# A change to a kernel

A Trainium2 kernel in Tile for eight cores. Each change is traced through the code before it is run; then its result is given, and at the end why.

## The inputs

From the reference program:

~~~python
D_MODEL = 1024
BATCH = 1
SEQ = 1024
DEPTH = 1
CHUNK = 64
Q_BLOCK = 128
MEM_LEN = 256
POOL_WIDTH = D_MODEL
POOL_WINDOWS = (2, 4, 8, 16)
POOL_GROUPS = len(POOL_WINDOWS)
POOL_GROUP_DIM = POOL_WIDTH // POOL_GROUPS
DIFF_HEADS = 8
DIFF_HEAD_DIM = 64
DIFF_WIDTH = DIFF_HEADS * 2 * DIFF_HEAD_DIM
LAMBDA_INIT_BASE = 0.8
LAMBDA_INIT_AMP = 0.6
LAMBDA_INIT_RATE = 0.3
REL_BUCKETS = 32
REL_MAX_DIST = 128
CROSS_HEADS = 4
CROSS_HEAD_DIM = D_MODEL // CROSS_HEADS
D_FF = 4 * D_MODEL
IN_WIDTH = POOL_WIDTH + 3 * DIFF_WIDTH
EPS = 1e-6
NEG_INF = -1e30
kernel_name = "hybrid_pool_diffattn_gated_encoder"
_drawn_inputs = setup_float32
def setup_float32(seed: int = 0) -> dict:
    key = jax.random.key(0)
    ks = jax.random.split(key, 32)
    f32 = jnp.float32
    def nrm(k, shape, fan_in):
        return jax.random.normal(k, shape, f32) * (fan_in ** -0.5)
    def gain(k, shape):
        return 1.0 + 0.05 * jax.random.normal(k, shape, f32)
    L = DEPTH
    return {
        "x": jax.random.normal(ks[0], (BATCH, SEQ, D_MODEL), f32),
        "mem": jax.random.normal(ks[1], (BATCH, MEM_LEN, D_MODEL), f32),
        "norm_mix_g": gain(ks[2], (L, D_MODEL)),
        "w_in": nrm(ks[3], (L, D_MODEL, IN_WIDTH), D_MODEL),
        "w_pool_group": nrm(ks[4], (L, POOL_GROUPS, POOL_GROUP_DIM, POOL_GROUP_DIM), POOL_GROUP_DIM),
        "pool_scale": gain(ks[5], (L, POOL_WIDTH)),
        "w_a_proj": nrm(ks[6], (L, POOL_WIDTH, D_MODEL), POOL_WIDTH),
        "lambda_q1": 0.1 * jax.random.normal(ks[7], (L, DIFF_HEAD_DIM), f32),
        "lambda_k1": 0.1 * jax.random.normal(ks[8], (L, DIFF_HEAD_DIM), f32),
        "lambda_q2": 0.1 * jax.random.normal(ks[9], (L, DIFF_HEAD_DIM), f32),
        "lambda_k2": 0.1 * jax.random.normal(ks[10], (L, DIFF_HEAD_DIM), f32),
        "subln_g": gain(ks[11], (L, 2 * DIFF_HEAD_DIM)),
        "rel_bias": 0.1 * jax.random.normal(ks[12], (REL_BUCKETS, DIFF_HEADS), f32),
        "w_b_proj": nrm(ks[13], (L, DIFF_WIDTH, D_MODEL), DIFF_WIDTH),
        "w_gate": nrm(ks[14], (L, D_MODEL, 2 * D_MODEL), D_MODEL),
        "b_gate": 0.01 * jax.random.normal(ks[15], (L, 2 * D_MODEL), f32),
        "w_out": nrm(ks[16], (L, D_MODEL, D_MODEL), D_MODEL),
        "norm_cross_g": gain(ks[17], (L, D_MODEL)),
        "norm_mem_g": gain(ks[18], (L, D_MODEL)),
        "w_cq": nrm(ks[19], (L, D_MODEL, D_MODEL), D_MODEL),
        "w_ckv": nrm(ks[20], (L, D_MODEL, 2 * D_MODEL), D_MODEL),
        "w_co": nrm(ks[21], (L, D_MODEL, D_MODEL), D_MODEL),
        "norm_mlp_g": gain(ks[22], (L, D_MODEL)),
        "w_ff1": nrm(ks[23], (L, D_MODEL, D_FF), D_MODEL),
        "w_ff2": nrm(ks[24], (L, D_FF, D_MODEL), D_FF),
        "final_norm_g": gain(ks[25], (D_MODEL,)),
    }
def setup_float32(seed=0):
    import zlib
    import numpy as np
    out = dict(_drawn_inputs(seed))
    spreads = {}
    factors = {'lambda_k1': 200.0,
     'lambda_q2': 8.0,
     'lambda_k2': 8.0,
     'subln_g': 2.698,
     'b_gate': 8.0,
     'norm_cross_g': 8.0,
     'norm_mem_g': 8.0,
     'lambda_q1': 64.0,
     'norm_mlp_g': 6.488}
    for name, (base, spread) in spreads.items():
        noise = np.random.default_rng([zlib.crc32(name.encode()), seed]).standard_normal(out[name].shape)
        drawn = base * np.exp(spread * noise) if base else spread * noise
        out[name] = __import__('jax').numpy.asarray(drawn.astype(out[name].dtype))
    for name, factor in factors.items():
        out[name] = (out[name] * factor).astype(out[name].dtype)
    return out
def setup_inputs():
    return {k: jnp.asarray(v).astype(jnp.bfloat16) for k, v in setup_float32(0).items()}
~~~

## The kernel

This version passes the check below.

~~~python
import numpy as np
import concourse.bass as bass
from concourse import mybir
from concourse.replica_groups import get_cc_xor_peer_info
AX = ("core_a", "core_b", "hbm")
BF = mybir.dt.bfloat16
F16 = mybir.dt.float16
F32 = mybir.dt.float32
AF = mybir.ActivationFunctionType
ALU = mybir.AluOpType
XAX = mybir.AxisListType.X
EPS = 1e-6
def input_shard_spec():
    return {
        "x": (None, AX, None),
        "w_gate": (None, None, AX),
        "b_gate": (None, AX),
        "rel_bias": (None, AX),
        "mem": (None, "hbm", None),
        "w_cq": (None, None, ("core_a", "core_b")),
        "w_co": (None, ("core_a", "core_b"), None),
        "w_ff1": (None, None, "hbm"),
        "w_ff2": (None, "hbm", None),
    }
def _bucket(rel):
    edges = [(1, 1), (2, 2), (3, 3), (4, 4), (5, 5), (6, 6), (7, 7), (8, 8), (12, 9), (16, 10),
             (23, 11), (32, 12), (46, 13), (64, 14), (91, 15)]
    n, b = abs(rel), 0
    for lo, v in edges:
        if n >= lo:
            b = v
    return b + (16 if rel > 0 else 0)
def _onehot():
    oh = np.zeros((32, 512), np.float32)
    for j in range(383):
        oh[_bucket(j - 255), j] += 1.0
        oh[15, j] -= 1.0
    return oh
def _pool_mats():
    m = np.zeros((8, 128, 384), np.float32)
    for c in range(8):
        w = (2, 4, 8, 16)[c // 2]
        for t in range(128):
            for d in range(w):
                s = t - d
                if s >= 0:
                    m[c, s, t] += 1.0 / w
                    m[c, s, 128 + t] += 1.0 / min(t + 1, w)
                else:
                    m[c, s + 128, 256 + t] += 1.0 / w
            m[c, t, t] -= 1.0
            m[c, t, 128 + t] -= 1.0
    return m.reshape(1024, 384)
def kernel(tc, ins, outs):
    nc = tc.nc
    out = outs[0]
    V, S, T, P, SP = nc.vector, nc.scalar, nc.tensor, nc.gpsimd, nc.sync
    groups = [list(range(8))]
    oh_c = nc.inline_tensor(_onehot(), name="oh_c")
    pm_c = nc.inline_tensor(_pool_mats(), name="pm_c")
    id_c = nc.inline_tensor(np.eye(128, dtype=np.float32), name="id_c")
    pid = nc.partition_id()
    x = ins["x"]
    w_in = ins["w_in"]
    def bcast(ap2d, n, parts=128):
        return bass.AP(ap2d.tensor, ap2d.offset, [[0, parts], [1, n]])
    def act(o, i, f=AF.Copy, **k):
        return S.activation(o, i, f, **k)
    def powr(o, ms, eps):
        act(o, ms, AF.Ln, bias=eps)
        act(o, o, AF.Exp, scale=-0.5)
    from contextlib import ExitStack
    es = ExitStack()
    with es:
        es.enter_context(tc.manual_schedule(engines={mybir.EngineType.SP}))
        W = es.enter_context(tc.sbuf_pool(name="W", bufs=6))
        K = es.enter_context(tc.sbuf_pool(name="K", bufs=1))
        dram = es.enter_context(tc.tile_pool(name="dram", bufs=1, space=bass.MemoryType.DRAM))
        S.preload_act_table_set("natural_log_exp_and_others")
        ident = K.tile([128, 128], F16, name="ident")
        identb = K.tile([128, 128], BF, name="identb")
        P.dma_start(ident[:], id_c[:, :])
        P.dma_start(identb[:], id_c[:, :])
        onesb = K.tile([128, 128], BF, name="onesb")
        V.memset(onesb[:], 1.0)
        epsc = K.tile([128, 1], F32, name="epsc")
        V.memset(epsc[:], EPS)
        rows = K.tile([64, 128], BF, name="rows")
        gT = K.tile([128, 64], F32, name="gT")
        xoT = K.tile([128, 8, 128], BF, name="xoT")
        poolA = K.tile([128, 8, 128], F16, name="poolA")
        gateA = K.tile([128, 16, 128], F16, name="gateA")
        oA = K.tile([128, 8, 128], F16, name="oA")
        gfB = K.tile([128, 1024], BF, name="gfB")
        pg = K.tile([128, 8, 256], BF, name="pg")
        tT = K.tile([128, 8, 128], F16, name="tT")
        ya = K.tile([128, 8, 128], F16, name="ya")
        xT = W.tile([128, 8, 8, 128], F16, name="xT", tag="W")
        wa = W.tile([128, 8, 1024], BF, name="wa", tag="W")
        wb = W.tile([128, 8, 1024], BF, name="wb", tag="W")
        wo = W.tile([128, 8, 1024], BF, name="wo", tag="W")
        Ga = W.tile([128, 8, 8, 128], F16, name="Ga", tag="W")
        Va = W.tile([128, 8, 1024], F16, name="Va", tag="W")
        psS = es.enter_context(tc.psum_pool(name="psS", bufs=1))
        def mmt(shape=(128, 512), dt=F32):
            return psS.tile(list(shape), dt, name="mm", tag="mm", bufs=2)
        def dense_T(w, rhs, h):
            pt = mmt((128, 4, 128))
            for j in range(4):
                c0 = (h * 4 + j) * 128
                for d in range(8):
                    T.matmul(pt[:, j, :], lhsT=w[:, d, c0:c0 + 128], rhs=rhs[:, d, :], start=(d == 0), stop=(d == 7))
            return pt
        def load_ff1(j):
            SP.dma_start(f1[j][:], ins["w_ff1"][0, :, j * 1024:(j + 1) * 1024].rearrange("(t p) c -> p t c", p=128))
        with tc.sbuf_pool(name="A", bufs=1) as A:
            wst = A.tile([128, 4, 8, 128], BF, name="wst")
            wg = A.tile([128, 8, 256], BF, name="wg")
            wc = A.tile([128, 8, 768], BF, name="wc")
            wco = A.tile([128, 2, 1024], BF, name="wco")
            wcqT = A.tile([128, 2, 1024], BF, name="wcqT")
            xo = A.tile([128, 1024], BF, name="xo")
            mem = A.tile([128, 1024], BF, name="mem")
            xoN = A.tile([128, 8, 128], F16, name="xoN", tag="t1")
            mnT = A.tile([128, 8, 128], F16, name="mnT", tag="t2")
            ckT = A.tile([128, 2, 128], F16, name="ckT")
            cvT = A.tile([128, 2, 128], F16, name="cvT")
            Gr = A.tile([128, 8, 128], F16, name="Gr")
            Vr = A.tile([128, 1024], F16, name="Vr")
            pm = A.tile([128, 384], F16, name="pm")
            Bm = A.tile([128, 256], BF, name="Bm")
            qT = A.tile([128, 1024], F16, name="qT")
            kT = A.tile([128, 1024], F16, name="kT")
            vu = A.tile([128, 8, 256], F16, name="vu")
            gateT = A.tile([128, 8, 2, 128], F16, name="gateT")
            oS = A.tile([128, 8, 128], F16, name="oS")
            oSS = A.tile([128, 8], F32, name="oSS")
            ccs = ExitStack()
            cc = ccs.enter_context(tc.collective(replica_groups=groups, sems=6,
                                  shared_outs=[xT[:], poolA[:], gateA[:], oA[:], Ga[:], Va[:]]))
            def wslice(c):
                return w_in[0, :, bass.ds(pid * 128 + ((1, 2, 3, 0)[c] * 1024), 128)].rearrange("(t p) c -> p t c", p=128)
            def row_load(eng, i, nm):
                eng.dma_start(rows[i * 8:(i + 1) * 8, :], ins[nm][0, :].rearrange("(t p) -> t p", p=128))
            row_load(S, 0, "norm_mix_g")
            row_load(S, 3, "norm_mem_g")
            row_load(S, 2, "norm_cross_g")
            S.dma_start(rows[40:42, :], ins["b_gate"][0, :].rearrange("(t p) -> t p", p=128))
            S.dma_start(rows[42:43, :], ins["subln_g"][0:1, :])
            relb = A.tile([32, 1], BF, name="relb")
            P.dma_start(relb[:], ins["rel_bias"][:, :])
            ohs = A.tile([32, 512], BF, name="ohs")
            P.dma_start(ohs[:], oh_c[:, :])
            row_load(P, 1, "pool_scale")
            row_load(P, 4, "norm_mlp_g")
            SP.dma_start(xo[:], x[0])
            SP.dma_start(mem[:], ins["mem"][0])
            hh = pid // 2
            SP.dma_start(wc[:, :, 0:256], ins["w_ckv"][0, :, bass.ds(hh * 256, 256)].rearrange("(t p) c -> p t c", p=128))
            SP.dma_start(wc[:, :, 256:512], ins["w_ckv"][0, :, bass.ds(hh * 256 + 1024, 256)].rearrange("(t p) c -> p t c", p=128))
            for c in (0, 1):
                SP.dma_start(wst[:, c], wslice(c))
            def tok_norm(src, dstT, gcol, jk, name):
                ss = A.tile([128, 2], F32, name=name + "s")
                V.scalar_tensor_tensor(jk, src[:], 1.0 / 1024, src[:], ALU.mult, ALU.mult, accum_out=ss[:, 0:1])
                powr(ss[:, 1:2], ss[:, 0:1], epsc[:, 0:1])
                xn = A.tile([128, 1024], F16, name="xn", bufs=2)
                V.tensor_scalar(xn[:], src[:], ss[:, 1:2], None, ALU.mult)
                for h in range(2):
                    pt = mmt((128, 4, 128), F16)
                    for d in range(4):
                        T.transpose(pt[:, d, :], xn[:, (h * 4 + d) * 128:(h * 4 + d + 1) * 128], ident[:])
                    V.tensor_tensor(dstT[:, h * 4:(h + 1) * 4, :], pt[:], gT[:, gcol + h * 4:gcol + h * 4 + 4].unsqueeze(2).to_broadcast([128, 4, 128]), ALU.mult)
            rp = psS.tile([128, 64], BF, name="rp", tag="po")
            T.transpose(rp[:, 0:43], rows[0:43, :], identb[0:43, 0:43])
            V.tensor_copy(gT[:, 0:43], rp[:, 0:43])
            V.tensor_scalar(gT[:, 16:24], gT[:, 16:24], 1.0 / 16.0, None, ALU.mult)
            V.tensor_scalar(gT[:, 42:43], gT[:, 42:43], 0.8, None, ALU.mult)
            tok_norm(xo, xoN, 0, wcqT[:, 0, :], "x")
            inc = cc.remote_dma_broadcast_einops(xT[:].rearrange("p r t f -> p r (t f)"), xoN[:].rearrange("p t f -> p (t f)"),
                                                 remote_sem=cc.sems[5], repeat="R p f -> S p R f")
            with tc.issue_after(cc.last_trigger.ins):
                P.memset(wc[0:1, 0, 512:513], 0.0)
            cc.wait_inc(cc.sems[5], inc, acquire=[xT[:]])
            SP.dma_start(gfB[:], bcast(ins["final_norm_g"][:], 1024))
            for c in (2, 3):
                SP.dma_start(wst[:, c], wslice(c))
            SP.dma_start(wc[:, :, 512:768], ins["w_cq"][0].rearrange("(t p) c -> p t c", p=128))
            SP.dma_start(wco[:], ins["w_co"][0].rearrange("(t p) c -> p t c", p=128))
            SP.dma_start(wg[:], ins["w_gate"][0].rearrange("(t p) c -> p t c", p=128))
            SP.dma_start(pg[:], ins["w_pool_group"][0].rearrange("g (t p) c -> p (g t) c", p=128))
            for w_, nm in ((wa, "w_a_proj"), (wb, "w_b_proj"), (wo, "w_out")):
                SP.dma_start(w_[:], ins[nm][0].rearrange("(t p) c -> p t c", p=128))
            f1 = [W.tile([128, 8, 1024], BF, name="f1_0", tag="W")]
            load_ff1(0)
            fp = psS.tile([128, 512], F32, name="fp", tag="po")
            rbB = A.tile([32, 128], BF, name="rbB")
            V.tensor_copy(rbB[:], relb[:, 0:1].to_broadcast([32, 128]))
            T.matmul(fp[:], lhsT=rbB[:], rhs=ohs[:], start=True, stop=True)
            Fs = A.tile([128, 512], BF, name="Fs")
            V.tensor_copy(Fs[:], fp[:])
            fd = dram.tile([128, 512], BF, name="fd")
            P.dma_start(fd[:], Fs[:])
            fda = fd[:]
            P.dma_start(Bm[:], bass.AP(fda.tensor, fda.offset + 127, [[511, 128], [1, 256]]))
            V.memset(Bm[0:64, 192:256], -1e30)
            P.dma_start(pm[:], pm_c[bass.ds(pid * 128, 128), :])
            lv = A.tile([128, 4, 64], BF, name="lv")
            for i, nm in enumerate(("lambda_q1", "lambda_k1", "lambda_q2", "lambda_k2")):
                P.dma_start(lv[:, i, :], bcast(ins[nm][0:1, :], 64))
            tok_norm(mem, mnT, 24, wcqT[:, 1, :], "m")
            def ckv_fill():
                pc = mmt((128, 4, 128))
                for e in range(4):
                    for d in range(8):
                        T.matmul(pc[:, e, :], lhsT=wc[:, d, e * 128:(e + 1) * 128], rhs=mnT[:, d, :], start=(d == 0), stop=(d == 7))
                act(ckT[:], pc[:, 0:2, :])
                act(cvT[:], pc[:, 2:4, :])
            def wcq_fill():
                for e in range(2):
                    pt = mmt((128, 1024), BF)
                    for d in range(8):
                        T.transpose(pt[:, d * 128:(d + 1) * 128], wc[:, d, 512 + e * 128:512 + (e + 1) * 128], identb[:])
                    act(wcqT[:, e, :], pt[:])
            def G_fill():
                for h in range(2):
                    pgm = mmt((128, 4, 128))
                    for d in range(4):
                        for e in range(2):
                            dd = h * 4 + d
                            T.matmul(pgm[:, d, :], lhsT=wcqT[:, e, dd * 128:(dd + 1) * 128], rhs=ckT[:, e, :], start=(e == 0), stop=(e == 1))
                    V.tensor_tensor(Gr[:, h * 4:(h + 1) * 4, :], pgm[:], gT[:, 16 + h * 4:20 + h * 4].unsqueeze(2).to_broadcast([128, 4, 128]), ALU.mult)
            def V_fill():
                for n in range(2):
                    pvm = mmt()
                    for e in range(2):
                        T.matmul(pvm[:], lhsT=cvT[:, e, :], rhs=wco[:, e, n * 512:(n + 1) * 512], start=(e == 0), stop=(e == 1))
                    act(Vr[:, n * 512:(n + 1) * 512], pvm[:])
            def G_send():
                inc = cc.remote_dma_broadcast_einops(Ga[:].rearrange("p r t f -> p r (t f)"), Gr[:].rearrange("p t f -> p (t f)"),
                                                     remote_sem=cc.sems[2], repeat="R p f -> S p R f")
                cc.wait_inc(cc.sems[2], inc, acquire=[Ga[:]])
            def V_send():
                inc = cc.remote_dma_broadcast_einops(Va[:], Vr[:], remote_sem=cc.sems[3], repeat="R p f -> S p R f")
                cc.wait_inc(cc.sems[3], inc, acquire=[Va[:]])
            ckv_fill()
            wcq_fill()
            G_fill()
            V_fill()
            def xo_fill():
                for h in range(2):
                    pt = mmt((128, 4, 128), BF)
                    for d in range(4):
                        T.transpose(pt[:, d, :], xo[:, (h * 4 + d) * 128:(h * 4 + d + 1) * 128], identb[:])
                    act(xoT[:, h * 4:(h + 1) * 4, :], pt[:])
            for hf in (1, 0):
                for c in range(2):
                    pq = mmt()
                    for d in range(8):
                        T.matmul(pq[:].rearrange("p (a b) -> p a b", a=4), lhsT=wst[:, c, d, :], rhs=xT[:, hf * 4:(hf + 1) * 4, d, :], start=(d == 0), stop=(d == 7))
                    if c == 0:
                        act(qT[:, hf * 512:(hf + 1) * 512], pq[:], scale=0.125)
                    else:
                        V.tensor_copy(kT[:, hf * 512:(hf + 1) * 512], pq[:])
            ls = A.tile([128, 8], F32, name="ls")
            lj = A.tile([128, 64], F32, name="lj")
            for i in range(2):
                V.tensor_tensor(lj[:], lv[:, 2 * i, :], lv[:, 2 * i + 1, :], ALU.mult)
                V.tensor_reduce(ls[:, i:i + 1], lj[:], XAX, ALU.add)
            act(ls[:, 2:4], ls[:, 0:2], AF.Exp)
            V.tensor_tensor(ls[:, 4:5], ls[:, 2:3], ls[:, 3:4], ALU.subtract)
            V.tensor_scalar(ls[:, 4:5], ls[:, 4:5], 0.2, None, ALU.add)
            V.scalar_tensor_tensor(ls[:, 5:6], ls[:, 4:5], -1.0, ls[:, 4:5], ALU.mult, ALU.max)
            V.tensor_scalar(ls[:, 5:6], ls[:, 5:6], 1.0, None, ALU.max)
            kap = A.tile([128, 4], F32, name="kap")
            V.reciprocal(kap[:, 0:1], ls[:, 5:6])
            V.scalar_tensor_tensor(kap[:, 1:2], ls[:, 4:5], -1.0, kap[:, 0:1], ALU.mult, ALU.mult)
            V.scalar_tensor_tensor(kap[:, 2:3], kap[:, 0:1], EPS, kap[:, 0:1], ALU.mult, ALU.mult)
            def vu_fill(t):
                pv = mmt((128, 2, 256))
                for j in range(2):
                    for d in range(8):
                        T.matmul(pv[:, j, :].rearrange("p (a c) -> p a c", a=2), lhsT=xT[:, t + j, d, :], rhs=wst[:, 2:4, d, :],
                                 start=(d == 0), stop=(d == 7))
                (act if t % 4 == 0 else V.tensor_copy)(vu[:, t:t + 2, :], pv[:])
            def pool_fill():
                for h in range(2):
                    pp = mmt((128, 4, 128))
                    for j in range(4):
                        i = h * 4 + j
                        T.matmul(pp[:, j, :], lhsT=vu[:, i, 128:256], rhs=pm[:, 128:256] if i == 0 else pm[:, 0:128], start=True, stop=(i == 0))
                        if i:
                            T.matmul(pp[:, j, :], lhsT=vu[:, i - 1, 128:256], rhs=pm[:, 256:384], start=False, stop=True)
                    act(poolT[:, h * 4:(h + 1) * 4, :], pp[:])
                inc = cc.remote_dma_broadcast_einops(poolA[:], poolT[:], remote_sem=cc.sems[0], rearrange="R p S f -> S p R f")
                cc.wait_inc(cc.sems[0], inc, acquire=[poolA[:]])
            def gate_fill(j, hf):
                pgt = mmt()
                for d in range(8):
                    T.matmul(pgt[:].rearrange("p (a b) -> p a b", a=4), lhsT=wg[:, d, j * 128:(j + 1) * 128], rhs=xT[:, hf * 4:(hf + 1) * 4, d, :], start=(d == 0), stop=(d == 7))
                th = A.tile([128, 512], F32, name="th", bufs=2)
                V.tensor_scalar(th[:], pgt[:], gT[:, 40 + j:41 + j], -80.0, ALU.add, ALU.max)
                act(th[:], th[:], AF.Exp, scale=-1.0)
                act(th[:], th[:], AF.Ln, bias=1.0)
                act(gateT[:, hf * 4:(hf + 1) * 4, j, :], th[:].rearrange("p (a b) -> p a b", a=4), AF.Exp, scale=-1.0)
            def gate_send():
                inc = cc.remote_dma_broadcast_einops(
                    gateA[:].rearrange("p (r j) f -> p r (j f)", j=2), gateT[:].rearrange("p s j f -> p s (j f)"),
                    remote_sem=cc.sems[1], rearrange="R p S f -> S p R f")
                cc.wait_inc(cc.sems[1], inc, acquire=[gateA[:]])
            st = {}
            poolT = A.tile([128, 8, 128], F16, name="poolT", tag="t2")
            oT = A.tile([128, 8, 128], F16, name="oT", tag="t1")
            def scores(i):
                L = 128 * (i + 1)
                mx = A.tile([128, 2], F32, name="mx", bufs=2)
                sm = A.tile([128, 2], F32, name="sm", bufs=2)
                ps_ = []
                for m in range(2):
                    sp = psS.tile([128, 1024], F32, name="sp", tag="sp", bufs=2)
                    lo = m * 64
                    b0 = max(0, L - 256)
                    for c0 in range(0, L, 512):
                        c1 = min(L, c0 + 512)
                        T.matmul(sp[:, c0:c1], lhsT=qT[lo:lo + 64, i * 128:(i + 1) * 128], rhs=kT[lo:lo + 64, c0:c1], start=True, stop=(c1 <= b0))
                    for blk in range(b0, L, 128):
                        o0 = 256 - (L - blk)
                        last = blk + 128 == L or (blk + 128) % 512 == 0
                        T.matmul(sp[:, blk:blk + 128], lhsT=identb[:], rhs=Bm[:, o0:o0 + 128], start=False, stop=last)
                    V.tensor_reduce(mx[:, m:m + 1], sp[:, 0:L], XAX, ALU.max, negate=True)
                    pp = A.tile([128, 1024], F16, name=f"p{m}", bufs=2)
                    act(pp[:, 0:L], sp[:, 0:L], AF.Exp, bias=mx[:, m:m + 1], accum_out=sm[:, m:m + 1])
                    ps_.append(pp)
                st[i] = (ps_, sm)
            def combine(i):
                L = 128 * (i + 1)
                pm_, sm = st[i]
                wv = A.tile([128, 2], F32, name="wv", bufs=2)
                V.reciprocal(wv[:], sm[:, 0:2])
                V.tensor_tensor(wv[:], wv[:], kap[:, 0:2], ALU.mult)
                aa = A.tile([128, 1024], F16, name="aa", bufs=2)
                V.tensor_scalar(pm_[1][:, 0:L], pm_[1][:, 0:L], wv[:, 1:2], None, ALU.mult)
                V.scalar_tensor_tensor(aa[:, 0:L], pm_[0][:, 0:L], wv[:, 0:1], pm_[1][:, 0:L], ALU.mult, ALU.add)
                at = psS.tile([128, 1024], F16, name="at", tag="at")
                for j in range(i + 1):
                    T.transpose(at[:, j * 128:(j + 1) * 128], aa[:, j * 128:(j + 1) * 128], ident[:])
                aT = A.tile([128, 1024], F16, name="aT", bufs=2)
                (act if i % 2 else V.tensor_copy)(aT[:, 0:L], at[:, 0:L])
                po = psS.tile([128, 512], F32, name="po", tag="po")
                for j in range(i + 1):
                    T.matmul(po[:, 0:128], lhsT=aT[:, j * 128:(j + 1) * 128], rhs=vu[:, j, 0:128], start=(j == 0), stop=(j == i))
                act(oS[:, i, :], po[:, 0:128], AF.Square, scale=128.0 ** -0.5, accum_out=oSS[:, i:i + 1])
                V.tensor_copy(oS[:, i, :], po[:, 0:128])
            def finish(lo):
                powr(oSS[:, lo:lo + 4], oSS[:, lo:lo + 4], kap[:, 2:3])
                on = A.tile([128, 4, 128], F16, name="on")
                V.tensor_tensor(on[:], oS[:, lo:lo + 4, :], oSS[:, lo:lo + 4].unsqueeze(2).to_broadcast([128, 4, 128]), ALU.mult)
                pt = mmt((128, 4, 128), F16)
                for j in range(4):
                    T.transpose(pt[:, j, :], on[:, j, :], ident[:])
                act(oT[:, lo:lo + 4, :], pt[:], scale=gT[:, 42:43])
            def group_fill():
                for h in range(2):
                    pt = mmt((128, 4, 128))
                    for j in range(4):
                        ct = h * 4 + j
                        g, dc = ct // 2, ct % 2
                        for c in range(2):
                            T.matmul(pt[:, j, :], lhsT=pg[:, 2 * g + c, dc * 128:(dc + 1) * 128], rhs=poolA[:, 2 * g + c, :], start=(c == 0), stop=(c == 1))
                    V.tensor_tensor(tT[:, h * 4:(h + 1) * 4, :], pt[:], gT[:, 8 + h * 4:12 + h * 4].unsqueeze(2).to_broadcast([128, 4, 128]), ALU.mult)
            def ya_fill(h):
                pt = dense_T(wa, tT, h)
                V.tensor_tensor(ya[:, h * 4:(h + 1) * 4, :], pt[:], gateA[:, h * 4:(h + 1) * 4, :], ALU.mult)
            scores(7)
            for t in range(0, 8, 2):
                vu_fill(t)
            scores(6)
            combine(7)
            pool_fill()
            scores(5)
            combine(6)
            gate_fill(0, 0)
            gate_fill(0, 1)
            scores(4)
            combine(5)
            gate_fill(1, 0)
            gate_fill(1, 1)
            gate_send()
            scores(3)
            combine(4)
            G_send()
            V_send()
            finish(4)
            group_fill()
            scores(2)
            combine(3)
            xo_fill()
            scores(1)
            combine(2)
            ya_fill(0)
            scores(0)
            combine(1)
            ya_fill(1)
            combine(0)
            finish(0)
            inc = cc.remote_dma_broadcast_einops(oA[:], oT[:], remote_sem=cc.sems[4], rearrange="R p S f -> S p R f")
            f1.append(W.tile([128, 8, 1024], BF, name="f1_1", tag="W"))
            with tc.issue_after(cc.last_trigger.ins):
                P.memset(f1[1][0:1, 0, 0:1], 0.0)
            load_ff1(1)
            cc.wait_inc(cc.sems[4], inc, acquire=[oA[:]])
            ccs.close()
        with tc.sbuf_pool(name="B", bufs=1, reuse_waits="tile") as B:
            hnm = B.tile([128, 1024], F16, name="hnm")
            frec = B.tile([128, 1024], F16, name="frec")
            oall = B.tile([128, 8, 1024], BF, name="oall")
            P.memset(oall[:], 0.0)
            cc2 = es.enter_context(tc.collective(replica_groups=groups, sems=3, shared_outs=[hnm[:], frec[:], oall[:]]))
            def to_mate(dst, src, sem):
                for arm in tc.SwitchCoreId([mybir.EngineType.Pool], n=128):
                    p = get_cc_xor_peer_info(arm.logical, 1)
                    cc2.remote_dma(dst, src, remote_sem=sem, pid=p.peer_pid, routing_id=p.peer_routing_id, dma_engine_mask=p.peer_dma_mask)
                    n = bin(p.peer_dma_mask).count("1")
                cc2.wait_inc(sem, n, acquire=[dst])
            f2 = []
            def load_ff2(j):
                t = W.tile([128, 8, 1024], BF, name=f"f2_{j}", tag="W")
                SP.dma_start(t[:], ins["w_ff2"][0, j * 1024:(j + 1) * 1024, :].rearrange("(t p) c -> p t c", p=128))
                f2.append(t)
            mT = B.tile([128, 8, 128], F16, name="mT")
            mt = B.tile([128, 8, 128], F32, name="mt")
            for h in range(2):
                pt = dense_T(wb, oA, h)
                sl = slice(h * 4, (h + 1) * 4)
                V.tensor_tensor(mt[:, sl, :], pt[:], gateA[:, 8 + h * 4:12 + h * 4, :], ALU.mult)
                V.tensor_tensor(mT[:, sl, :], mt[:, sl, :], ya[:, sl, :], ALU.add)
            load_ff2(0)
            def norm_T(hT, name, gcol=None):
                sq = B.tile([128, 8, 128], BF, name=name + "sq", tag="sq")
                hn = B.tile([128, 8, 128], F16, name=name)
                rb = B.tile([128, 128], F32, name=name + "rb", tag="rb")
                ps = psS.tile([128, 512], F32, name="ps", tag="po")
                for h in range(2):
                    act(sq[:, h * 4:(h + 1) * 4, :], hT[:, h * 4:(h + 1) * 4, :], AF.Square)
                for d in range(8):
                    T.matmul(ps[:, 0:128], lhsT=onesb[:], rhs=sq[:, d, :], start=(d == 0), stop=(d == 7))
                act(rb[:], ps[:, 0:128], AF.Ln, scale=1.0 / 1024, bias=epsc[:, 0:1])
                act(rb[:], rb[:], AF.Exp, scale=-0.5)
                for d in range(8):
                    if gcol is None:
                        V.tensor_tensor(hn[:, d, :], hT[:, d, :], rb[:], ALU.mult)
                    else:
                        V.scalar_tensor_tensor(hn[:, d, :], hT[:, d, :], gT[:, gcol + d:gcol + d + 1], rb[:], ALU.mult, ALU.mult)
                return hn
            h1 = B.tile([128, 8, 128], F32, name="h1")
            for h in range(2):
                pt = dense_T(wo, mT, h)
                V.tensor_tensor(h1[:, h * 4:(h + 1) * 4, :], pt[:], xoT[:, h * 4:(h + 1) * 4, :], ALU.add)
            load_ff2(1)
            hn1 = norm_T(h1, "hn1")
            sc = psS.tile([128, 1024], F32, name="sp", tag="sp", bufs=2)
            for n in range(2):
                for d in range(8):
                    T.matmul(sc[:, n * 512:(n + 1) * 512].rearrange("p (r f) -> p r f", r=4), lhsT=hn1[:, d, :], rhs=Ga[:, n * 4:(n + 1) * 4, d, :], start=(d == 0), stop=(d == 7))
            cmx = B.tile([128, 4], F32, name="cmx")
            csm = B.tile([128, 4], F32, name="csm")
            cp = B.tile([128, 1024], F16, name="cp")
            pT = B.tile([128, 8, 128], F16, name="pT")
            V.tensor_reduce(cmx[:], sc[:].rearrange("p (h m) -> p h m", h=4), XAX, ALU.max)
            V.tensor_scalar(cmx[:], cmx[:], -1.0, None, ALU.mult)
            for h in range(4):
                act(cp[:, h * 256:(h + 1) * 256], sc[:, h * 256:(h + 1) * 256], AF.Exp, bias=cmx[:, h:h + 1], accum_out=csm[:, h:h + 1])
            V.reciprocal(csm[:], csm[:])
            for h in range(4):
                V.tensor_scalar(cp[:, h * 256:(h + 1) * 256], cp[:, h * 256:(h + 1) * 256], csm[:, h:h + 1], None, ALU.mult)
            for h in range(2):
                pt = mmt((128, 4, 128), F16)
                for j in range(4):
                    T.transpose(pt[:, j, :], cp[:, (h * 4 + j) * 128:(h * 4 + j + 1) * 128], ident[:])
                act(pT[:, h * 4:(h + 1) * 4, :], pt[:])
            h2 = B.tile([128, 8, 128], F32, name="h2")
            h2h = B.tile([128, 8, 128], F16, name="h2h")
            for h in range(2):
                pt = dense_T(Va, pT, h)
                sl = slice(h * 4, (h + 1) * 4)
                V.tensor_tensor(h2[:, sl, :], pt[:], h1[:, sl, :], ALU.add)
            V.tensor_copy(h2h[:], h2[:])
            hn2 = norm_T(h2, "hn2", 32)
            to_mate(hnm[:], hn2[:].rearrange("p t f -> p (t f)"), cc2.sems[0])
            fT = B.tile([128, 2, 16, 128], BF, name="fT")
            fo = [psS.tile([128, 1024], F32, name="sp", tag="sp", bufs=2) for _ in range(2)]
            def ff1(who, rhs):
                for b in range(4):
                    pt = mmt((128, 4, 128))
                    w = f1[b // 2]
                    for j in range(4):
                        c0 = ((b % 2) * 4 + j) * 128
                        for d in range(8):
                            T.matmul(pt[:, j, :], lhsT=w[:, d, c0:c0 + 128], rhs=rhs[:, d * 128:(d + 1) * 128], start=(d == 0), stop=(d == 7))
                    rl = B.tile([128, 4, 128], BF, name="rl", bufs=2)
                    act(rl[:], pt[:], AF.Relu)
                    V.tensor_tensor(fT[:, who, b * 4:(b + 1) * 4, :], rl[:], rl[:], ALU.mult)
            def ff2(who, k0, k1, start, stop):
                for n in range(2):
                    for k in range(k0, k1):
                        T.matmul(fo[who][:, n * 512:(n + 1) * 512], lhsT=fT[:, who, k, :], rhs=f2[k // 8][:, k % 8, n * 512:(n + 1) * 512],
                                 start=(start and k == k0), stop=(stop and k == k1 - 1))
            ff1(0, hn2[:].rearrange("p t f -> p (t f)"))
            ff1(1, hnm[:])
            ff2(0, 0, 4, True, False)
            ff2(1, 0, 16, True, True)
            fpart = B.tile([128, 1024], F16, name="fpart")
            act(fpart[:, 0:512], fo[1][:, 0:512])
            V.tensor_copy(fpart[:, 512:1024], fo[1][:, 512:1024])
            to_mate(frec[:], fpart[:], cc2.sems[1])
            for n in range(2):
                for d in range(4):
                    c0 = (n * 4 + d) * 128
                    T.matmul(fo[0][:, c0:c0 + 128], lhsT=h2h[:, n * 4 + d, :], rhs=ident[:], start=False, stop=False)
            ff2(0, 4, 16, False, False)
            for n in range(2):
                T.matmul(fo[0][:, n * 512:(n + 1) * 512], lhsT=ident[:], rhs=frec[:, n * 512:(n + 1) * 512], start=False, stop=True)
            fs = B.tile([128, 4], F32, name="fs")
            fj = B.tile([128, 1024], BF, name="fj", tag="sq")
            for n in range(2):
                act(fj[:, n * 512:(n + 1) * 512], fo[0][:, n * 512:(n + 1) * 512], AF.Square, scale=1.0 / 32, accum_out=fs[:, n:n + 1])
            V.tensor_tensor(fs[:, 2:3], fs[:, 0:1], fs[:, 1:2], ALU.add)
            act(fs[:, 3:4], fs[:, 2:3], AF.Ln, bias=epsc[:, 0:1])
            act(fs[:, 3:4], fs[:, 3:4], AF.Exp, scale=-0.5)
            ob = B.tile([128, 1024], BF, name="ob")
            V.scalar_tensor_tensor(ob[:], fo[0][:], fs[:, 3:4], gfB[:], ALU.mult, ALU.mult)
            for arm in tc.SwitchCoreId([mybir.EngineType.Pool], n=128):
                r = arm.logical % 8
                if r:
                    p = get_cc_xor_peer_info(arm.logical, r)
                    cc2.remote_dma(oall[:, r, :], ob[:], remote_sem=cc2.sems[2], pid=p.peer_pid, routing_id=p.peer_routing_id, dma_engine_mask=p.peer_dma_mask)
                else:
                    P.tensor_copy(oall[:, 0, :], ob[:])
                    tot = sum(bin(get_cc_xor_peer_info(arm.logical + q, q).peer_dma_mask).count("1") for q in range(1, 8))
                    cc2.wait_inc(cc2.sems[2], tot, acquire=[oall[:]])
            SP.dma_start(out=out[0].rearrange("(r p) f -> p r f", p=128), in_=oall[:])
~~~

## The check

Each version is built for the chip and then run in the instruction-level simulator with its race detector on. The run must end, and the outputs must be finite and agree with the reference within bounds. A version can fail by a data race, a semaphore race, a deadlock, NaN or inf, wrong values, a read of memory that it has not written, or a refusal by the build. The simulator fills memory that was never written with NaN and refuses most reads of bytes that still belong to an earlier tile. Tile gives a tile its slot at its first write; tiles of one tag take their slots in the order in which the code first writes them, while other ready work may be reordered; a deadlock over slots is found when the kernel is built.

## Change 1, to the kernel above

~~~diff
--- before.py
+++ after.py
@@ -31,7 +31,7 @@
             b = v
     return b + (16 if rel > 0 else 0)
 def _onehot():
-    oh = np.zeros((32, 512), np.float32)
+    oh = np.zeros((32, 512), np.float16)
     for j in range(383):
         oh[_bucket(j - 255), j] += 1.0
         oh[15, j] -= 1.0
@@ -50,7 +50,7 @@
                     m[c, s + 128, 256 + t] += 1.0 / w
             m[c, t, t] -= 1.0
             m[c, t, 128 + t] -= 1.0
-    return m.reshape(1024, 384)
+    return m.reshape(1024, 384).astype(np.float16)
 def kernel(tc, ins, outs):
     nc = tc.nc
     out = outs[0]
@@ -58,7 +58,7 @@
     groups = [list(range(8))]
     oh_c = nc.inline_tensor(_onehot(), name="oh_c")
     pm_c = nc.inline_tensor(_pool_mats(), name="pm_c")
-    id_c = nc.inline_tensor(np.eye(128, dtype=np.float32), name="id_c")
+    id_c = nc.inline_tensor(np.eye(128, dtype=np.float16), name="id_c")
     pid = nc.partition_id()
     x = ins["x"]
     w_in = ins["w_in"]
@@ -79,8 +79,6 @@
         S.preload_act_table_set("natural_log_exp_and_others")
         ident = K.tile([128, 128], F16, name="ident")
         identb = K.tile([128, 128], BF, name="identb")
-        P.dma_start(ident[:], id_c[:, :])
-        P.dma_start(identb[:], id_c[:, :])
         onesb = K.tile([128, 128], BF, name="onesb")
         V.memset(onesb[:], 1.0)
         epsc = K.tile([128, 1], F32, name="epsc")
@@ -95,7 +93,7 @@
         pg = K.tile([128, 8, 256], BF, name="pg")
         tT = K.tile([128, 8, 128], F16, name="tT")
         ya = K.tile([128, 8, 128], F16, name="ya")
-        xT = W.tile([128, 8, 8, 128], F16, name="xT", tag="W")
+        xT = W.tile([128, 2, 8, 4, 128], F16, name="xT", tag="W")
         wa = W.tile([128, 8, 1024], BF, name="wa", tag="W")
         wb = W.tile([128, 8, 1024], BF, name="wb", tag="W")
         wo = W.tile([128, 8, 1024], BF, name="wo", tag="W")
@@ -136,33 +134,46 @@
             oS = A.tile([128, 8, 128], F16, name="oS")
             oSS = A.tile([128, 8], F32, name="oSS")
             ccs = ExitStack()
-            cc = ccs.enter_context(tc.collective(replica_groups=groups, sems=6,
+            cc = ccs.enter_context(tc.collective(replica_groups=groups, sems=7,
                                   shared_outs=[xT[:], poolA[:], gateA[:], oA[:], Ga[:], Va[:]]))
             def wslice(c):
                 return w_in[0, :, bass.ds(pid * 128 + ((1, 2, 3, 0)[c] * 1024), 128)].rearrange("(t p) c -> p t c", p=128)
             def row_load(eng, i, nm):
                 eng.dma_start(rows[i * 8:(i + 1) * 8, :], ins[nm][0, :].rearrange("(t p) -> t p", p=128))
+            relb = A.tile([32, 1], BF, name="relb")
+            ohs = A.tile([32, 512], F16, name="ohs")
+            SP.dma_start(xo[:], x[0])
+            S.dma_start(relb[:], ins["rel_bias"][:, :])
+            S.dma_start(ohs[:], oh_c[:, :])
+            S.dma_start(ident[:], id_c[:, :])
             row_load(S, 0, "norm_mix_g")
-            row_load(S, 3, "norm_mem_g")
-            row_load(S, 2, "norm_cross_g")
-            S.dma_start(rows[40:42, :], ins["b_gate"][0, :].rearrange("(t p) -> t p", p=128))
-            S.dma_start(rows[42:43, :], ins["subln_g"][0:1, :])
-            relb = A.tile([32, 1], BF, name="relb")
-            P.dma_start(relb[:], ins["rel_bias"][:, :])
-            ohs = A.tile([32, 512], BF, name="ohs")
-            P.dma_start(ohs[:], oh_c[:, :])
+            P.memset(Bm[0:64, 192:256], -1e30)
+            row_load(P, 3, "norm_mem_g")
+            row_load(P, 2, "norm_cross_g")
+            P.dma_start(rows[40:42, :], ins["b_gate"][0, :].rearrange("(t p) -> t p", p=128))
+            P.dma_start(rows[42:43, :], ins["subln_g"][0:1, :])
             row_load(P, 1, "pool_scale")
             row_load(P, 4, "norm_mlp_g")
-            SP.dma_start(xo[:], x[0])
+            for c in (0, 1):
+                SP.dma_start(wst[:, c], wslice(c))
             SP.dma_start(mem[:], ins["mem"][0])
             hh = pid // 2
             SP.dma_start(wc[:, :, 0:256], ins["w_ckv"][0, :, bass.ds(hh * 256, 256)].rearrange("(t p) c -> p t c", p=128))
-            SP.dma_start(wc[:, :, 256:512], ins["w_ckv"][0, :, bass.ds(hh * 256 + 1024, 256)].rearrange("(t p) c -> p t c", p=128))
-            for c in (0, 1):
-                SP.dma_start(wst[:, c], wslice(c))
-            def tok_norm(src, dstT, gcol, jk, name):
+            fp = psS.tile([128, 512], F32, name="fp", tag="po")
+            rbB = A.tile([32, 128], BF, name="rbB")
+            V.tensor_copy(rbB[:], relb[:, 0:1].to_broadcast([32, 128]))
+            T.matmul(fp[:], lhsT=rbB[:], rhs=ohs[:], start=True, stop=True)
+            Fs = A.tile([128, 512], BF, name="Fs")
+            V.tensor_copy(Fs[:], fp[:])
+            fd = dram.tile([128, 512], BF, name="fd")
+            S.dma_start(fd[:], Fs[:])
+            fda = fd[:]
+            def tok_norm(src, dstT, gcol, jk, name, on_act, sent=None):
                 ss = A.tile([128, 2], F32, name=name + "s")
-                V.scalar_tensor_tensor(jk, src[:], 1.0 / 1024, src[:], ALU.mult, ALU.mult, accum_out=ss[:, 0:1])
+                if on_act:
+                    act(jk, src[:], AF.Square, scale=1.0 / 32, accum_out=ss[:, 0:1])
+                else:
+                    V.scalar_tensor_tensor(jk, src[:], 1.0 / 1024, src[:], ALU.mult, ALU.mult, accum_out=ss[:, 0:1])
                 powr(ss[:, 1:2], ss[:, 0:1], epsc[:, 0:1])
                 xn = A.tile([128, 1024], F16, name="xn", bufs=2)
                 V.tensor_scalar(xn[:], src[:], ss[:, 1:2], None, ALU.mult)
@@ -171,51 +182,52 @@
                     for d in range(4):
                         T.transpose(pt[:, d, :], xn[:, (h * 4 + d) * 128:(h * 4 + d + 1) * 128], ident[:])
                     V.tensor_tensor(dstT[:, h * 4:(h + 1) * 4, :], pt[:], gT[:, gcol + h * 4:gcol + h * 4 + 4].unsqueeze(2).to_broadcast([128, 4, 128]), ALU.mult)
-            rp = psS.tile([128, 64], BF, name="rp", tag="po")
-            T.transpose(rp[:, 0:43], rows[0:43, :], identb[0:43, 0:43])
-            V.tensor_copy(gT[:, 0:43], rp[:, 0:43])
-            V.tensor_scalar(gT[:, 16:24], gT[:, 16:24], 1.0 / 16.0, None, ALU.mult)
-            V.tensor_scalar(gT[:, 42:43], gT[:, 42:43], 0.8, None, ALU.mult)
-            tok_norm(xo, xoN, 0, wcqT[:, 0, :], "x")
-            inc = cc.remote_dma_broadcast_einops(xT[:].rearrange("p r t f -> p r (t f)"), xoN[:].rearrange("p t f -> p (t f)"),
-                                                 remote_sem=cc.sems[5], repeat="R p f -> S p R f")
+                    if sent is not None:
+                        sent(h)
+            V.tensor_copy(identb[:], ident[:])
+            rp = psS.tile([128, 8], BF, name="rp", tag="po")
+            T.transpose(rp[:], rows[0:8, :], identb[0:8, 0:8])
+            V.tensor_copy(gT[:, 0:8], rp[:])
+            xinc = []
+            def x_send(h):
+                xinc.append(cc.remote_dma_broadcast_einops(xT[:, h].rearrange("p r t f -> p r (t f)"),
+                                                           xoN[:, h * 4:(h + 1) * 4, :].rearrange("p t f -> p (t f)"),
+                                                           remote_sem=cc.sems[5 + h], repeat="R p f -> S p R f"))
+            tok_norm(xo, xoN, 0, wcqT[:, 0, :], "x", False, x_send)
             with tc.issue_after(cc.last_trigger.ins):
-                P.memset(wc[0:1, 0, 512:513], 0.0)
-            cc.wait_inc(cc.sems[5], inc, acquire=[xT[:]])
-            SP.dma_start(gfB[:], bcast(ins["final_norm_g"][:], 1024))
+                P.memset(wc[0:1, 0, 256:257], 0.0)
+            SP.dma_start(wc[:, :, 256:512], ins["w_ckv"][0, :, bass.ds(hh * 256 + 1024, 256)].rearrange("(t p) c -> p t c", p=128))
             for c in (2, 3):
                 SP.dma_start(wst[:, c], wslice(c))
+            S.dma_start(Bm[0:64, 0:192], bass.AP(fda.tensor, fda.offset + 127, [[511, 64], [1, 192]]))
+            S.dma_start(Bm[64:128, :], bass.AP(fda.tensor, fda.offset + 127 + 64 * 511, [[511, 64], [1, 256]]))
             SP.dma_start(wc[:, :, 512:768], ins["w_cq"][0].rearrange("(t p) c -> p t c", p=128))
             SP.dma_start(wco[:], ins["w_co"][0].rearrange("(t p) c -> p t c", p=128))
             SP.dma_start(wg[:], ins["w_gate"][0].rearrange("(t p) c -> p t c", p=128))
             SP.dma_start(pg[:], ins["w_pool_group"][0].rearrange("g (t p) c -> p (g t) c", p=128))
             for w_, nm in ((wa, "w_a_proj"), (wb, "w_b_proj"), (wo, "w_out")):
                 SP.dma_start(w_[:], ins[nm][0].rearrange("(t p) c -> p t c", p=128))
+            SP.dma_start(gfB[:], bcast(ins["final_norm_g"][:], 1024))
             f1 = [W.tile([128, 8, 1024], BF, name="f1_0", tag="W")]
             load_ff1(0)
-            fp = psS.tile([128, 512], F32, name="fp", tag="po")
-            rbB = A.tile([32, 128], BF, name="rbB")
-            V.tensor_copy(rbB[:], relb[:, 0:1].to_broadcast([32, 128]))
-            T.matmul(fp[:], lhsT=rbB[:], rhs=ohs[:], start=True, stop=True)
-            Fs = A.tile([128, 512], BF, name="Fs")
-            V.tensor_copy(Fs[:], fp[:])
-            fd = dram.tile([128, 512], BF, name="fd")
-            P.dma_start(fd[:], Fs[:])
-            fda = fd[:]
-            P.dma_start(Bm[:], bass.AP(fda.tensor, fda.offset + 127, [[511, 128], [1, 256]]))
-            V.memset(Bm[0:64, 192:256], -1e30)
+            for h in range(2):
+                cc.wait_inc(cc.sems[5 + h], xinc[h], acquire=[xT[:, h]])
+            rp2 = psS.tile([128, 64], BF, name="rp2", tag="po")
+            T.transpose(rp2[:, 0:43], rows[0:43, :], identb[0:43, 0:43])
+            V.tensor_copy(gT[:, 8:43], rp2[:, 8:43])
+            V.tensor_scalar(gT[:, 16:24], gT[:, 16:24], 1.0 / 16.0, None, ALU.mult)
+            V.tensor_scalar(gT[:, 42:43], gT[:, 42:43], 0.8, None, ALU.mult)
+            tok_norm(mem, mnT, 24, wcqT[:, 1, :], "m", True)
             P.dma_start(pm[:], pm_c[bass.ds(pid * 128, 128), :])
             lv = A.tile([128, 4, 64], BF, name="lv")
             for i, nm in enumerate(("lambda_q1", "lambda_k1", "lambda_q2", "lambda_k2")):
                 P.dma_start(lv[:, i, :], bcast(ins[nm][0:1, :], 64))
-            tok_norm(mem, mnT, 24, wcqT[:, 1, :], "m")
-            def ckv_fill():
+            def ckv_fill(half):
                 pc = mmt((128, 4, 128))
-                for e in range(4):
+                for e in range(2):
                     for d in range(8):
-                        T.matmul(pc[:, e, :], lhsT=wc[:, d, e * 128:(e + 1) * 128], rhs=mnT[:, d, :], start=(d == 0), stop=(d == 7))
-                act(ckT[:], pc[:, 0:2, :])
-                act(cvT[:], pc[:, 2:4, :])
+                        T.matmul(pc[:, e, :], lhsT=wc[:, d, half * 256 + e * 128:half * 256 + (e + 1) * 128], rhs=mnT[:, d, :], start=(d == 0), stop=(d == 7))
+                act((ckT, cvT)[half][:], pc[:, 0:2, :])
             def wcq_fill():
                 for e in range(2):
                     pt = mmt((128, 1024), BF)
@@ -237,16 +249,11 @@
                         T.matmul(pvm[:], lhsT=cvT[:, e, :], rhs=wco[:, e, n * 512:(n + 1) * 512], start=(e == 0), stop=(e == 1))
                     act(Vr[:, n * 512:(n + 1) * 512], pvm[:])
             def G_send():
-                inc = cc.remote_dma_broadcast_einops(Ga[:].rearrange("p r t f -> p r (t f)"), Gr[:].rearrange("p t f -> p (t f)"),
+                incs[2] = cc.remote_dma_broadcast_einops(Ga[:].rearrange("p r t f -> p r (t f)"), Gr[:].rearrange("p t f -> p (t f)"),
                                                      remote_sem=cc.sems[2], repeat="R p f -> S p R f")
-                cc.wait_inc(cc.sems[2], inc, acquire=[Ga[:]])
             def V_send():
-                inc = cc.remote_dma_broadcast_einops(Va[:], Vr[:], remote_sem=cc.sems[3], repeat="R p f -> S p R f")
-                cc.wait_inc(cc.sems[3], inc, acquire=[Va[:]])
-            ckv_fill()
-            wcq_fill()
-            G_fill()
-            V_fill()
+                incs[3] = cc.remote_dma_broadcast_einops(Va[:], Vr[:], remote_sem=cc.sems[3], repeat="R p f -> S p R f")
+            ckv_fill(0)
             def xo_fill():
                 for h in range(2):
                     pt = mmt((128, 4, 128), BF)
@@ -257,7 +264,7 @@
                 for c in range(2):
                     pq = mmt()
                     for d in range(8):
-                        T.matmul(pq[:].rearrange("p (a b) -> p a b", a=4), lhsT=wst[:, c, d, :], rhs=xT[:, hf * 4:(hf + 1) * 4, d, :], start=(d == 0), stop=(d == 7))
+                        T.matmul(pq[:].rearrange("p (a b) -> p a b", a=4), lhsT=wst[:, c, d, :], rhs=xT[:, d // 4, hf * 4:(hf + 1) * 4, d % 4, :], start=(d == 0), stop=(d == 7))
                     if c == 0:
                         act(qT[:, hf * 512:(hf + 1) * 512], pq[:], scale=0.125)
                     else:
@@ -280,7 +287,7 @@
                 pv = mmt((128, 2, 256))
                 for j in range(2):
                     for d in range(8):
-                        T.matmul(pv[:, j, :].rearrange("p (a c) -> p a c", a=2), lhsT=xT[:, t + j, d, :], rhs=wst[:, 2:4, d, :],
+                        T.matmul(pv[:, j, :].rearrange("p (a c) -> p a c", a=2), lhsT=xT[:, d // 4, t + j, d % 4, :], rhs=wst[:, 2:4, d, :],
                                  start=(d == 0), stop=(d == 7))
                 (act if t % 4 == 0 else V.tensor_copy)(vu[:, t:t + 2, :], pv[:])
             def pool_fill():
@@ -292,23 +299,24 @@
                         if i:
                             T.matmul(pp[:, j, :], lhsT=vu[:, i - 1, 128:256], rhs=pm[:, 256:384], start=False, stop=True)
                     act(poolT[:, h * 4:(h + 1) * 4, :], pp[:])
-                inc = cc.remote_dma_broadcast_einops(poolA[:], poolT[:], remote_sem=cc.sems[0], rearrange="R p S f -> S p R f")
-                cc.wait_inc(cc.sems[0], inc, acquire=[poolA[:]])
+                incs[0] = cc.remote_dma_broadcast_einops(poolA[:], poolT[:], remote_sem=cc.sems[0], rearrange="R p S f -> S p R f")
             def gate_fill(j, hf):
                 pgt = mmt()
                 for d in range(8):
-                    T.matmul(pgt[:].rearrange("p (a b) -> p a b", a=4), lhsT=wg[:, d, j * 128:(j + 1) * 128], rhs=xT[:, hf * 4:(hf + 1) * 4, d, :], start=(d == 0), stop=(d == 7))
+                    T.matmul(pgt[:].rearrange("p (a b) -> p a b", a=4), lhsT=wg[:, d, j * 128:(j + 1) * 128], rhs=xT[:, d // 4, hf * 4:(hf + 1) * 4, d % 4, :], start=(d == 0), stop=(d == 7))
                 th = A.tile([128, 512], F32, name="th", bufs=2)
                 V.tensor_scalar(th[:], pgt[:], gT[:, 40 + j:41 + j], -80.0, ALU.add, ALU.max)
                 act(th[:], th[:], AF.Exp, scale=-1.0)
                 act(th[:], th[:], AF.Ln, bias=1.0)
                 act(gateT[:, hf * 4:(hf + 1) * 4, j, :], th[:].rearrange("p (a b) -> p a b", a=4), AF.Exp, scale=-1.0)
             def gate_send():
-                inc = cc.remote_dma_broadcast_einops(
+                incs[1] = cc.remote_dma_broadcast_einops(
                     gateA[:].rearrange("p (r j) f -> p r (j f)", j=2), gateT[:].rearrange("p s j f -> p s (j f)"),
                     remote_sem=cc.sems[1], rearrange="R p S f -> S p R f")
-                cc.wait_inc(cc.sems[1], inc, acquire=[gateA[:]])
             st = {}
+            incs = {}
+            def arrive(i, t):
+                cc.wait_inc(cc.sems[i], incs[i], acquire=[t[:]])
             poolT = A.tile([128, 8, 128], F16, name="poolT", tag="t2")
             oT = A.tile([128, 8, 128], F16, name="oT", tag="t1")
             def scores(i):
@@ -377,8 +385,14 @@
             scores(6)
             combine(7)
             pool_fill()
+            ckv_fill(1)
+            wcq_fill()
             scores(5)
             combine(6)
+            G_fill()
+            V_fill()
+            G_send()
+            V_send()
             gate_fill(0, 0)
             gate_fill(0, 1)
             scores(4)
@@ -386,12 +400,12 @@
             gate_fill(1, 0)
             gate_fill(1, 1)
             gate_send()
+            arrive(0, poolA)
             scores(3)
             combine(4)
-            G_send()
-            V_send()
             finish(4)
             group_fill()
+            arrive(1, gateA)
             scores(2)
             combine(3)
             xo_fill()
@@ -403,6 +417,8 @@
             ya_fill(1)
             combine(0)
             finish(0)
+            arrive(2, Ga)
+            arrive(3, Va)
             inc = cc.remote_dma_broadcast_einops(oA[:], oT[:], remote_sem=cc.sems[4], rearrange="R p S f -> S p R f")
             f1.append(W.tile([128, 8, 1024], BF, name="f1_1", tag="W"))
             with tc.issue_after(cc.last_trigger.ins):
~~~

### Trace

1. The hunks in order.
 - `_onehot`, `_pool_mats` and `id_c` become fp16 constants.
 - The two Pool loads of `ident`/`identb` go.
 - `xT` becomes `[128, 2, 8, 4, 128]` in tag W.
 - The collective has 7 semaphores.
 - Small loads move between the S and P queues, and `ohs` is F16.
 - The `Bm` memset moves to Pool, ahead of the load, and the `fp`/`Fs`/`fd` block moves up (tag po).
 - `tok_norm` gains `on_act` and `sent`.
 - `rp` is split into `rp` (8 columns) and `rp2` (tag po), and `identb` is copied from `ident`.
 - x is sent in two halves on `sems[5]` and `sems[6]`; the gating memset moves to `wc[0:1, 0, 256:257]`.
 - `Bm` is loaded in two parts, `gfB` is loaded later, and the x waits move later.
 - `ckv_fill` is split by half (tag mm, reading `mnT`).
 - The xT indices change to `xT[:, d // 4, …, d % 4, :]`.
 - The sends store into `incs`, and `arrive` does the waits.
 - `ckv_fill(1)`, `wcq_fill`, `G_fill`, `V_fill`, `G_send` and `V_send` move between the scores/combine calls.

2. Constants. Does any S-queue DMA cast? The Trainium skill's DMA page says a cast during DMA belongs to the GpSimd queue only. `oh_c` fp16 goes to `ohs` F16 and `id_c` fp16 goes to `ident` F16; `relb` and `rows` are bf16 from bf16 inputs. Nothing casts. `pm` is F16 from fp16. The values ±1, 0 and 1/w are exact, and the entries with `1.0 / min(t + 1, w)` were rounded to F16 by the DMA before. Closed.

3. `identb`. `V.tensor_copy(identb[:], ident[:])` is written before the first use, `T.transpose(rp[:], rows[0:8, :], identb[0:8, 0:8])`. Closed by that order in the trace.

4. `gT`. `rp` is `[128, 8]`, from rows 0..7 (`norm_mix_g`), and fills gT 0:8, which `tok_norm(xo, …, 0, …)` reads. `rp2` takes rows 0..42: 8-15 by `row_load(P, 1)`, 16-23 by `(P, 2)`, 24-31 by `(P, 3)`, 32-39 by `(P, 4)`, 40-41 by b_gate, 42 by subln. Columns 8:43 are copied before the scalings of 16:24 and 42:43 and before the mem norm reads 24:32. The 43-column bf16 transpose has an odd count, which may zero column 43 of a 64-column tile; nobody reads it. Closed.

5. Tag po, one slot: `fp`, `rp`, `rp2`, then the `po` tiles. `fp` is read by the `Fs` copy, `rp` by the gT copy and `rp2` by its own copy, each before the next tile's write. No later reader remains. Closed.

6. `Bm`. The memset covers rows 0:64, columns 192:256. The loads cover rows 0:64, columns 0:192 and rows 64:128, all columns. These are disjoint and complete. The second load starts at `127 + 64 * 511`, the old pattern's row 64; its last element is 127 + 127·511 + 255 = 65279, below 65536. Both read `fd` through `fda.tensor`, as one tensor written earlier in the trace. Closed.

7. x halves. `xT[:, h]` is `[128, 8, 4, 128]`, rearranged to `[128, 8, 512]`; the source is 4·128 = 512 columns. For d = 0, 3, 4, 7 the reader takes (0,0), (0,3), (1,0), (1,3), which are chunks 0, 3, 4, 7. Each half has its own semaphore and its own `xinc[h]`. Both waits precede the first xT matmul. The tile stays 16 KiB per partition. `SP.dma_start(wc[:, :, 256:512], …)` is held by the memset placed after the last x trigger; that trigger needs `xo`, `ident` and rows 0..7, none of which sits behind that DMA on SP. No cycle here.

8. `tok_norm` on ACT: Square with scale 1/32 sums x²/1024, the same mean as the Vector form. The junk `wcqT[:, 1, :]` is rewritten by `wcq_fill` before `G_fill` reads it. Closed.

9. `incs`. The dict is bound before the first send that stores into it (`pool_fill()`). `arrive(0)` precedes `group_fill`, `arrive(1)` precedes `ya_fill(0)`, and `arrive(2)` and `arrive(3)` precede `ccs.close()` and the readers in pool B. Each semaphore has one send and one wait. Every send precedes its wait in the code of every core. Closed.

10. `ckv_fill` halves. Half 0 reads wc columns 0..255 and half 1 reads 256..511; `pc[:, 0:2, :]` is written and read. Both halves use `rhs=mnT[:, d, :]`. Half 0 runs early, but half 1 now stands after `pool_fill()`:
 `pool_fill()` / `ckv_fill(1)` / `wcq_fill()`.
 Does anything share `mnT`'s bytes? `mnT = A.tile(…, tag="t2")` and `poolT = A.tile(…, tag="t2")`, in pool A with `bufs=1`. They share one slot. In the old code all four `mnT` column groups were read in `ckv_fill()`, long before `pool_fill`, so `mnT` was free when `poolT` was written.

11. Slot t2 by hand. `mnT` gets its slot at the `tok_norm` write. Its release depends on all its accessors, and the last are the 16 matmuls of `ckv_fill(1)`. `poolT`'s first write is `act(poolT[:, h * 4:(h + 1) * 4, :], pp[:])` with h = 0, inside `pool_fill`. That activation must therefore wait for `ckv_fill(1)`, although it comes earlier in the code. Can Tile resolve it by running `ckv_fill(1)` first? Its data are ready: `wc`, `mnT`. What it needs is a PSUM slot for `pc = mmt((128, 4, 128))`.

12. Tag mm by hand, `bufs=2`. The order of first writes is: … `pv` for t = 4, `pv` for t = 6, then `pp` (h = 0), `pp` (h = 1), then `pc` of `ckv_fill(1)`. The scores and combine calls between use tags sp, at and po, not mm. Each `pv` is freed by its `vu` copy. `pp0` takes one slot and `pp1` the other. `pc` must come after both in that order, so it needs `pp0` or `pp1` freed.
 - `pp0` is freed after `act(poolT[:, 0:4, :], pp0)`, which needs slot t2.
 - `pp1` is freed after `act(poolT[:, 4:8, :], pp1)`, which needs the same `poolT` slot.
 - Slot t2 is freed after the matmuls of `ckv_fill(1)` into `pc`.
 - `pc` needs a slot of mm.
 The cycle is closed: act(poolT) → release of mnT → matmul into pc → release of a pp → act(poolT). Reordering ready work does not help, since tiles of one tag are first written in code order and both mm slots are held.

13. Could it instead appear as a stale read of `mnT`? That would need `poolT` to receive the slot before `mnT`'s last reader. The release waits for all accessors, the later-coded matmuls included, so the allocation waits rather than overwriting. The fault is a slot deadlock, found when the kernel is built.

14. Tag t1 and W, for completeness. `xoN`'s last reader is the second x send, and `oT` is first written in `finish(4)`; no overlap. `Ga` and `Va` are named in `shared_outs` at the collective's entry; how their slot is given there is not printed. The W order `wa`, `wb`, `wo`, `f1_0` is unchanged, and `f1_0` can still take xT's slot after the last `gate_fill`. No finding.

15. Weighing. The queues, casts, indices, semaphores and `Bm` split close. The late `ckv_fill(1)` keeps `mnT` alive across `poolT`'s first write in a one-slot tag, while `pool_fill` holds both mm slots that `ckv_fill(1)` needs. That holds on every schedule and is met at build time, before any value is computed. The forecast is a deadlock.

Verdict before the run: it deadlocks (chance of passing: 4 in 100).

### Result

The version deadlocked.

~~~text
concourse.bass_interp.DeadlockException: Deadlock detected!
Tile mm_492 (needed by I-493, InstMatmult from kernel.py::229) is waiting for a slot of tag 'mm' (without tag= or offset=, a tile's tag is its name) of pool 'psS' (bufs=2); all of that tag's slots are held by mm_472, mm_481.
Tile f1_0_228 (needed by I-229, InstDMACopy from kernel.py::113) is waiting for a slot of tag 'W' of pool 'W' (bufs=6); all of that tag's slots are held by Ga_132, Va_133, wa_129, wb_130, wo_131, xT_128.
Tile poolT_334 (needed by I-480, InstActivation from kernel.py::68) is waiting for a slot of tag 't2' of pool 'A' (bufs=1); all of that tag's slots are held by mnT_148.
Tile on_969 (needed by I-970, InstTensorTensor from kernel.py::365) is waiting for a slot of tag 'on' (without tag= or offset=, a tile's tag is its name) of pool 'A' (bufs=1); all of that tag's slots are held by on_744.
If the tiles on a line above must be live at the same time, raise bufs= for their tag or give some of them another tag.
Core 0, ins I-491, InstRemoteDMABroadcastHostgenTriggerAnt from kernel.py::302 deadlocked waiting for instruction I-490, InstActivation from kernel.py::68 to complete in instruction I-491
Core 0, ins I-491, InstRemoteDMABroadcastHostgenTriggerAnt from kernel.py::302 deadlocked waiting for instruction I-480, InstActivation from kernel.py::68 to complete in instruction I-491
Core 0, ins I-494, InstMatmult from kernel.py::229 deadlocked waiting for instruction I-493, InstMatmult from kernel.py::229 to start in instruction I-494
Core 0, ins I-495, InstMatmult from kernel.py::229 deadlocked waiting for instruction I-494, InstMatmult from kernel.py::229 to start in instruction I-495
Core 0, ins I-501, InstMatmult from kernel.py::229 deadlocked waiting for instruction I-5
~~~

## Trying a fix

Step 12 found this fault: mm_472 and mm_481 are `pp` for h = 0 and 1, mm_492 is `pc`, and I-480 waits for mnT_148's slot. A repair must finish reading `mnT` before `poolT`; moving `ckv_fill(1)` costs no SBUF. The message is cut.

~~~diff
--- before.py
+++ after.py
@@ -385,6 +385,6 @@
             scores(6)
             combine(7)
+            ckv_fill(1)
             pool_fill()
-            ckv_fill(1)
             wcq_fill()
             scores(5)
~~~

`pc` now follows the last `pv` in tag mm and needs only `vu` copies; its 16 matmuls then free `mnT` before either `pp` tile is written. `wcq_fill` still waits only for earlier work, and no space is added. The late `arrive` calls, the half sends of x and the split `Bm` loads have not been run to their end, so a hidden race or wrong value remains the main risk. Chance of passing: 80 in 100.

The patched version passed the check.

The run confirms that the new order removes the slot cycle and that the late `arrive` calls, the halved x sends and the split `Bm` loads end cleanly in the simulator; the patched version was not run on a chip. The patch cures the fault and gives up only the place of `ckv_fill(1)` behind `pool_fill()`. "Before either `pp` tile is written" is too strong: `pp` for h = 0 can take the slot of the last `pv`. "A repair must finish reading `mnT` before `poolT`" is too strong as well: a slot for `poolT` outside tag t2 could also break the cycle.

## Why change 1 failed

The deciding rule comes from the check text: a tile takes its slot at its first write, and tiles of one tag are first written in code order. Ready work may be reordered, but `pc` may not pass the two `pp` tiles.

Before the change, the one `ckv_fill()` stood ahead of `pool_fill()`, so the readers of `mnT` needed no slot whose release waited for `poolT`. The patch restores that order for half 1.

On a chip. The build stops while the instructions are being ordered, so no program exists and nothing reaches a chip.

The trace in hindsight. The forecast was right, and by the true cause. One slip, on which nothing rests: the four column groups that step 10 gives to `mnT` are those of `wc` in the old `ckv_fill()`, and each of them reads all eight chunks of `mnT`. Steps 10 to 12 decided it and, that slip aside, hold. Recounted: 2 × 8 = 16 matmuls in `ckv_fill(1)`, and 127 + 127·511 + 255 = 65279 in step 6. Step 13's doubt, a stale read of `mnT` instead of a wait, is settled by the message, which shows a wait. Step 14 left how `Ga` and `Va` get their slots as unprinted; the message shows both holding W slots, with no bearing on the cycle. The trace named no second fault, and the patched version showed none.

To carry over. When a change moves a tile's last reader past the first write of the tile that is to take its slot, list every slot that the moved reader itself needs and check whether freeing one of them waits, directly or through other work, for that write.
